# A change to a kernel

A Trainium2 kernel in Tile. Each change is traced through the code before it is run; then its result is given, and at the end why.

## The inputs

From the reference program:

~~~python
D_MODEL = 1024
BATCH = 1
SEQ = 256
DEPTH = 1
RMS_EPS = 1e-6
NEG_INF = -1e30
SSD_EXPAND = 2
SSD_D_INNER = SSD_EXPAND * D_MODEL
SSD_HEAD_DIM = 64
SSD_N_HEADS = SSD_D_INNER // SSD_HEAD_DIM
SSD_N_GROUPS = 8
SSD_D_STATE = 128
SSD_CONV = 4
SSD_CHUNK = 128
SSD_GN = SSD_N_GROUPS * SSD_D_STATE
SSD_CONV_DIM = SSD_D_INNER + 2 * SSD_GN
ATT_HEAD_DIM = 64
ATT_N_HEADS = 16
ATT_WIDTH = ATT_N_HEADS * ATT_HEAD_DIM
MOBA_BLOCK = 256
MOBA_TOPK = 3
ATT_Q_BLOCK = 128
ROPE_THETA = 500000.0
ROT_DIM = ATT_HEAD_DIM // 4
FFN_HIDDEN = 2816
FFN_CONV = 3
IN_SIZES = (SSD_D_INNER, SSD_CONV_DIM, SSD_N_HEADS, ATT_WIDTH, ATT_WIDTH, ATT_WIDTH, 2 * D_MODEL)
IN_DIM = int(sum(IN_SIZES))
IN_OFFSETS = tuple(int(v) for v in np.cumsum(IN_SIZES)[:-1])
kernel_name = "hybrid_ssd_moba_convffn_block"
_drawn_inputs = setup_inputs
def setup_inputs(seed: int = 0) -> dict:
    key = jax.random.key(seed)
    ks = jax.random.split(key, 20)
    f32 = jnp.float32
    def nrm(k, shape, scale):
        return jax.random.normal(k, shape, f32) * scale
    L = DEPTH
    dt0 = jnp.exp(jax.random.uniform(ks[5], (L, SSD_N_HEADS), f32, np.log(1e-3), np.log(1e-1)))
    return {
        "x": nrm(ks[0], (BATCH, SEQ, D_MODEL), 1.0),
        "norm1_w": 1.0 + nrm(ks[1], (L, D_MODEL), 0.02),
        "w_in": nrm(ks[2], (L, D_MODEL, IN_DIM), D_MODEL ** -0.5),
        "b_gate": nrm(ks[3], (L, 2 * D_MODEL), 0.01),
        "ssd_conv_w": nrm(ks[4], (L, SSD_CONV, SSD_CONV_DIM), SSD_CONV ** -0.5),
        "ssd_conv_b": nrm(ks[6], (L, SSD_CONV_DIM), 0.01),
        "ssd_dt_bias": dt0 + jnp.log(-jnp.expm1(-dt0)),
        "ssd_a_log": jnp.log(jax.random.uniform(ks[7], (L, SSD_N_HEADS), f32, 1.0, 16.0)),
        "ssd_d": 1.0 + nrm(ks[8], (L, SSD_N_HEADS), 0.01),
        "ssd_norm_w": 1.0 + nrm(ks[9], (L, SSD_D_INNER), 0.02),
        "w_ssd_proj": nrm(ks[10], (L, SSD_D_INNER, D_MODEL), SSD_D_INNER ** -0.5),
        "w_att_proj": nrm(ks[11], (L, ATT_WIDTH, D_MODEL), ATT_WIDTH ** -0.5),
        "w_out": nrm(ks[12], (L, D_MODEL, D_MODEL), D_MODEL ** -0.5),
        "norm2_w": 1.0 + nrm(ks[13], (L, D_MODEL), 0.02),
        "w_ffn_up": nrm(ks[14], (L, D_MODEL, 2 * FFN_HIDDEN), D_MODEL ** -0.5),
        "ffn_conv_w": nrm(ks[15], (L, FFN_CONV, FFN_HIDDEN), FFN_CONV ** -0.5),
        "ffn_conv_b": nrm(ks[16], (L, FFN_HIDDEN), 0.01),
        "w_ffn_down": nrm(ks[17], (L, FFN_HIDDEN, D_MODEL), FFN_HIDDEN ** -0.5),
        "norm_f_w": 1.0 + nrm(ks[18], (D_MODEL,), 0.02),
    }
def setup_inputs(seed=0):
    import zlib
    import numpy as np
    out = dict(_drawn_inputs(seed))
    spreads = {}
    factors = {'norm1_w': 3.098,
     'b_gate': 8.0,
     'ssd_conv_b': 7.258,
     'ssd_d': 64.0,
     'ssd_norm_w': 5.329,
     'norm2_w': 3.991,
     'ffn_conv_b': 24.192,
     'norm_f_w': 8.43}
    for name, (base, spread) in spreads.items():
        noise = np.random.default_rng([zlib.crc32(name.encode()), seed]).standard_normal(out[name].shape)
        drawn = base * np.exp(spread * noise) if base else spread * noise
        out[name] = __import__('jax').numpy.asarray(drawn.astype(out[name].dtype))
    for name, factor in factors.items():
        out[name] = (out[name] * factor).astype(out[name].dtype)
    return out
~~~

## The kernel

This version passes the check below. Parts that the changes do not touch are left out, as marked.

~~~python
from contextlib import ExitStack
import numpy as np
import concourse.bass as bass
import concourse.tile as tile
from concourse import mybir
F32 = mybir.dt.float32
U16 = mybir.dt.uint16
F32R = mybir.dt.float32r
I32 = mybir.dt.int32
AF = mybir.ActivationFunctionType
ALU = mybir.AluOpType
PSUM = bass.MemoryType.PSUM
DRAM = bass.MemoryType.DRAM
PE_ONLY = {mybir.EngineType.PE}
IN_ORDER = {mybir.EngineType.PE, mybir.EngineType.Activation, mybir.EngineType.DVE}
P = 128
T = 256
D = 1024
KD = D // P
NG = 8
NH = 32
EPS = 1e-6
FH = 2816
NF = FH // P
C_N1, C_N2 = 0, 8
C_NW, C_D = 24, 40
C_CW, C_CB = 56, 184
C_FW, C_FB = 216, 282
C_DTB, C_AL = 304, 336
NPAR = 368
C_ID = 256
C_SEL = C_ID + P
C_MASK = C_SEL + NH
HEAD = [0] + [KD + 512 * k for k in (1, 2, 3, 4, 6, 8)]
WARM = 7
X_TURNED = (2, 4, 6)
BY_DRAM = (1, 6)
def block_kernel(tc, xtok_d, head_d, par_d, nf_d, con_d, rope_d, win_d, wgate_d, bg_d, watt_d, wssd_d, wout_d, wup_d, wdn_d, out_d):
    nc = tc.nc
    st = ExitStack()
    pool = lambda name, bufs=1, **kw: st.enter_context(tc.tile_pool(name=name, bufs=bufs, **kw))
    with st:
        const = pool("const")
        wpool = pool("w")
        pairs = pool("pairs")
        dram = pool("dram", space=DRAM)
        ps_mm = pool("ps_mm", space=PSUM)
        st_s = ExitStack()
        ps_s = st_s.enter_context(tc.tile_pool(name="ps_s", bufs=1, space=PSUM))
        work = pool("work")
        par = const.tile([P, NPAR], F32, name="par")
        con = const.tile([P, C_MASK + 6 * P], F32, name="con")
        rope = const.tile([P, 2, T], F32, name="rope")
        head = const.tile([P, KD + 4 * D], F32, name="head")
        gates = head[:, KD:].rearrange("p (c n) -> p c n", c=2)
        wdt = con[:, 0:C_ID].rearrange("p (k h) -> p k h", h=NH)
        ident = con[:, C_ID:C_SEL]
        sel = con[:, C_SEL:C_MASK]
        masks = con[:, C_MASK:].rearrange("p (a b) -> p a b", b=P)
        mmask = masks[:, 0:3, :]
        amask = masks[:, 3:6, :]
        tri = masks[:, 0, :]
        ones = const.tile([P, P], F32, name="ones")
        nc.vector.memset(ones, 1.0)
        mhalf = const.tile([P, 2], F32, name="mhalf")
        nc.gpsimd.memset(mhalf, -0.5)
        one1 = const.tile([P, 1], F32, name="one1")
        nc.scalar.activation(one1, ones[:, 0:1], AF.Abs_reciprocal_sqrt)
        warm = ps_mm.tile([P, 2, T], F32, tag="mm", bufs=4, name="warm")
        with tc.manual_schedule(engines=PE_ONLY):
            for _ in range(WARM):
                nc.tensor.matmul(warm[:, 0, 0:P], ones, ones, start=True, stop=True)
        def flat(ap):
            return ap.rearrange("p a b -> p (a b)")
        def col(c):
            return par[:, c : c + 1]
        def new_pair(name):
            return pairs.tile([P, 2, T], F32R, tag="pair", bufs=32, name=name)
        def load_raw(src, nk=KD, cuts=((0, KD),)):
            raw = wpool.tile([P, 8, 256], F32, tag="raw", bufs=3, name="raw")
            for k0, k1 in cuts:
                k1 = min(k1, nk)
                nc.sync.dma_start(raw[:, k0:k1], src[:, k0:k1])
            return raw
        def split_high(raw, k0, n):
            hi = wpool.tile([P, 4, 256], F32R, tag="hi", bufs=4, name="hi")
            split_half.hi = nc.scalar.activation(hi[:, :n], raw[:, k0 : k0 + n], AF.Copy)
            return hi
        def split_half(raw, k0, n, hi=None):
            hi = hi or split_high(raw, k0, n)
            split_half.last_hi = split_half.hi_before
            split_half.hi_before = split_half.hi
            lo = wpool.tile([P, 4, 256], F32R, tag="lo", bufs=4, name="lo")
            split_half.lo = nc.vector.tensor_tensor(lo[:, :n], raw[:, k0 : k0 + n], hi[:, :n].bitcast(F32),
                                                    op=ALU.subtract)
            return hi, lo, n
        split_half.hi_before = None
        def split_unit(raw, nk=KD):
            return [split_half(raw, k0, min(4, nk - k0)) for k0 in range(0, nk, 4)]
        seq = []
        for g in range(NG):
            seq += [(win_d[0, g], KD), (win_d[1, g], KD), (win_d[2, g], KD)]
            if g % 2:
                seq += [(win_d[i, j], KD) for i, j in ((3, g // 2), (4, g))[:: -1 if g == NG - 1 else 1] if (i, j) != (3, 0)]
            else:
                seq += [(win_d[4, g], KD)] + [(wgate_d[g // 2, :, b : b + 8], 8) for b in (0, 8)]
        seq += [(wssd_d[h, :, b : b + 8], 8) for h in range(2) for b in (0, 8, 16, 24)]
        seq += [(watt_d[h, :, b : b + 8], 8) for h in range(2) for b in (0, 8)]
        seq += [(wout_d[h, :, b : b + 8], 8) for b in (0, 8) for h in range(2)]
        seq += [(wup_d[f], KD) for f in range(NF)]
        DOWN = ((0, 2), (2, 6), (6, 10), (10, 14), (14, 18), (18, 22))
        seq += [(wdn_d[h, :, 2 * a : 2 * b], 2 * (b - a)) for h in range(2) for a, b in DOWN]
        raws, units = [], []
        def load_to(n):
            while len(raws) < min(n, len(seq)):
                raws.append(load_raw(*seq[len(raws)], cuts=((0, KD),) if raws else ((4, KD), (0, 4))))
        def next_unit():
            i = next_unit.i
            next_unit.i += 1
            load_to(i + 3)
            split_to(i + 2)
            return units[i]
        def split_to(n):
            while len(units) < min(n, len(seq)):
                i = len(units)
                units.append(split_unit(raws[i], seq[i][1]))
        next_unit.i = 0
        def mm_passes(ps, halves, act, passes, first=True, k0=0):
            tiles = [(w, kk) for *w, n in halves for kk in range(n)]
            jobs = [(w, x, k, m) for ws in passes for k in range(len(tiles)) for w, x in ws for m in range(2)]
            with tc.manual_schedule(engines=PE_ONLY):
                for i, (w, x, k, m) in enumerate(jobs):
                    wt, kk = tiles[k]
                    nc.tensor.matmul(ps[:, m, :], wt[w][:, kk, m * P : m * P + P], act[k0 + k][:, x, :],
                                     start=first and i == 0, stop=i == len(jobs) - 1)
        def mm_unit(ps, halves, act, first=True, last=True, k0=0, apart=False):
# ... lines 137 to 144 left out
            with tc.manual_schedule(engines=PE_ONLY):
                for k, m in km:
# ... lines 147 to 149 left out
                    wl = lo[:, kk, m * P : m * P + P]
                    a = first and k == 0 and (m == 0 or apart)
                    z = last and k == nk - 1 and (m == 1 or apart)
                    nc.tensor.matmul(ps[m], wh, xh, start=a, stop=False)
                    nc.tensor.matmul(ps[m], wh, xl, start=False, stop=False)
                    nc.tensor.matmul(ps[m], wl, xh, start=False, stop=z)
        def mm_wide(ps, halves, act, k0=0, nk=KD):
            tiles = [(hi, lo, kk) for hi, lo, n in halves for kk in range(n)]
            with tc.manual_schedule(engines=PE_ONLY):
                for k, (hi, lo, kk) in enumerate(tiles, k0):
                    for m in range(2):
                        nc.tensor.matmul(flat(ps[m]), hi[:, kk, m * P : m * P + P], flat(act[k]), start=(k == 0),
                                         stop=False)
                for k, (hi, lo, kk) in enumerate(tiles, k0):
                    for m in range(2):
                        nc.tensor.matmul(ps[m][:, 1], lo[:, kk, m * P : m * P + P], act[k][:, 0, :], start=False,
                                         stop=(k == nk - 1))
        def mm_halves(ps, halves, act):
            tiles = [(hi, lo, kk) for hi, lo, n in halves for kk in range(n)]
            with tc.manual_schedule(engines=PE_ONLY):
                for m in range(2):
                    for k, (hi, lo, kk) in enumerate(tiles):
                        nc.tensor.matmul(flat(ps[m]), hi[:, kk, m * P : m * P + P], flat(act[k]), start=(k == 0),
                                         stop=False)
                    for k, (hi, lo, kk) in enumerate(tiles):
                        nc.tensor.matmul(ps[m][:, 1], lo[:, kk, m * P : m * P + P], act[k][:, 0, :], start=False,
                                         stop=(k == KD - 1))
        def joined(dst, ps):
            for m in range(2):
                nc.scalar.activation(dst[:, m], ps[m][:, 1], AF.Copy)
                nc.vector.tensor_tensor(dst[:, m], ps[m][:, 0], dst[:, m], op=ALU.add)
        def mm_tok(ps, halves, act, k0, nk, by_token=False, cs=(0, 1), cols=slice(0, 512), apart=False):
            kt = [(hi, lo, kk) for hi, lo, n in halves for kk in range(0, n, 2)]
            order = [(k, c) for k in range(len(kt)) for c in cs]
            if by_token:
                order.sort(key=lambda x: x[1])
            with tc.manual_schedule(engines=PE_ONLY):
                for k, c in order:
                    hi, lo, kk = kt[k]
                    wh, wl = (w[:, kk : kk + 2].rearrange("p a b -> p (a b)")[:, cols] for w in (hi, lo))
                    xh, xl = (act[k0 + k][:, i, c * P : c * P + P] for i in range(2))
                    o = ps[c].rearrange("p a b -> p (a b)")
                    o = o[:, 0 : cols.stop - cols.start] if apart else o[:, cols]
                    nc.tensor.matmul(o, xh, wh, start=(k == 0 if apart else k0 + k == 0), stop=False)
                    nc.tensor.matmul(o, xh, wl, start=False, stop=False)
                    nc.tensor.matmul(o, xl, wh, start=False, stop=(k0 + k == nk - 1))
        def mm_tile():
            return ps_mm.tile([P, 2, T], F32, tag="mm", bufs=4, name="mm")
        def split_pair(dst, src):
            nc.scalar.activation(dst[:, 0, :], src, AF.Copy)
            nc.vector.tensor_tensor(dst[:, 1, :], src, dst[:, 0, :].bitcast(F32), op=ALU.subtract)
        def rms_rstd(y, parts, inv_n, more=None):
            n = y.shape[1]
            v, h, a = (work.tile([P, 2], F32, tag=t, bufs=2, name=t)[:, 0:n] for t in ("rv", "rh", "ra"))
            nc.vector.tensor_scalar(v, parts, inv_n, EPS, op0=ALU.mult, op1=ALU.add)
            if more is not None:
                nc.vector.scalar_tensor_tensor(v, more, inv_n, v, op0=ALU.mult, op1=ALU.add)
            nc.vector.tensor_scalar(y.bitcast(I32), v.bitcast(I32), -0.5, 0x5F3759DF, op0=ALU.mult, op1=ALU.add)
            nc.vector.tensor_scalar(h, v, -0.5, None, op0=ALU.mult)
            for _ in range(3):
                if n == 1:
                    nc.vector.scalar_tensor_tensor(a, y, y, h, op0=ALU.mult, op1=ALU.mult)
                else:
                    nc.vector.tensor_tensor(a, y, y, op=ALU.mult)
                    nc.vector.tensor_tensor(a, a, h, op=ALU.mult)
                nc.vector.scalar_tensor_tensor(y, a, 1.5, y, op0=ALU.add, op1=ALU.mult)
        def rms_stat(sqs, inv_n):
            ps = ps_s.tile([P, 2, T], F32, tag="ss", bufs=2, name="stat")
            jobs = [(sq, ones[:, 0:1]) for sq in sqs]
            with tc.manual_schedule(engines=PE_ONLY):
                for i, (sq, one) in enumerate(jobs):
                    for c in range(2):
                        nc.tensor.matmul(ps[:, 0, c : c + 1], sq[:, c * P : c * P + P], one,
                                         start=(i == 0 and c == 0), stop=(i == len(jobs) - 1 and c == 1))
            y = work.tile([P, 2], F32, tag="ry", bufs=2, name="ry")
            v, a = (work.tile([P, 2], F32, tag=t, bufs=2, name=t) for t in ("rv", "ra"))
            with tc.high_priority():
                nc.scalar.activation(v, ps[:, 0, 0:2], AF.Identity, scale=inv_n, bias=eps)
                nc.gpsimd.tensor_tensor(y, v, mhalf, op=ALU.pow)
                nc.gpsimd.tensor_tensor(a, y, y, op=ALU.mult)
                nc.gpsimd.tensor_tensor(a, a, v, op=ALU.mult)
                nc.gpsimd.tensor_scalar(a, a, -0.5, 1.5, op0=ALU.mult, op1=ALU.add)
                nc.gpsimd.tensor_tensor(y, y, a, op=ALU.mult)
            return y
        def rms_bcast(y):
            pb = ps_s.tile([P, 2, T], F32, tag="ss", bufs=2, name="pb")
            for c in range(2):
                nc.tensor.matmul(pb[:, 0, c * P : c * P + P], y[:, c : c + 1].to_broadcast([P, P]), ident,
                                 start=True, stop=True)
            return pb[:, 0, :]
        def scaled_pairs(name, srcs, ws):
            ps = [new_pair(name) for _ in srcs]
            for p, src, w in zip(ps, srcs, ws):
                nc.scalar.activation(p[:, 0, :], src, AF.Identity, scale=w)
            for p, src, w in zip(ps, srcs, ws):
                nc.vector.scalar_tensor_tensor(p[:, 1, :], src, w, p[:, 0, :].bitcast(F32), op0=ALU.mult,
                                               op1=ALU.subtract)
            return ps
        ssp_st = ExitStack()
        ssp = ssp_st.enter_context(tc.tile_pool(name="ssp", bufs=1))
        st_in = ExitStack()
        inp = st_in.enter_context(tc.tile_pool(name="inp", bufs=1))
        chan = head[:, KD:].rearrange("p (k two n) -> p k two n", k=KD, two=2)
        xk = [chan[:, k, 0] for k in range(KD)]
        vk = [chan[:, k, 1] for k in range(KD)]
        xw = inp.tile([P, KD, T], F32, name="xw")
        sq = inp.tile([P, KD, T], F32, name="sq")
        for a, b in zip(HEAD, HEAD[1:]):
            nc.sync.dma_start(head[:, a:b], head_d[P * a : P * b].rearrange("(p n) -> p n", p=P))
        nc.sync.dma_start(con[:, 0:C_MASK], con_d[:, 0:C_MASK])
        load_to(1)
        nc.sync.dma_start(par, par_d)
        load_to(2)
        nc.sync.dma_start(con[:, C_MASK:], con_d[:, C_MASK:])
        nc.sync.dma_start(rope, rope_d)
        eps = const.tile([P, 1], F32, name="eps")
        mh, root, rr, rstd1 = (work.tile([P, 2], F32, name=n) for n in ("n1mh", "n1r", "n1rr", "rstd1"))
        vt0 = ssp.tile([P, 2, T], F32, tag="vt", bufs=2, name="vt")
        ps_dt = ps_s.tile([P, 2, T], F32, tag="ss", bufs=2, name="ps_dt")
        hn = [new_pair("hn") for _ in range(KD)]
        dtp = inp.tile([P, T], F32, name="dtp")
        hnf = [sq[:, k] for k in range(KD)]
        with tc.manual_schedule(engines=IN_ORDER):
            nc.vector.memset(eps, EPS)
            psv = mm_tile()
            stat = ps_s.tile([P, 2, T], F32, tag="at", bufs=2, name="stat")
            def v_raw(k, c):
                nc.tensor.matmul(psv[:, c, :], xw[:, k, c * P : c * P + P], vk[k], start=(k == 0 and c == 0),
                                 stop=(k == KD - 1 and c == 1))
            def weigh(k):
                nc.vector.tensor_scalar(xw[:, k], xk[k], head[:, k : k + 1], None, op0=ALU.mult)
            def add(a, b):
                nc.vector.tensor_tensor(sq[:, a], sq[:, a], sq[:, b], op=ALU.add)
            def stats():
                for c in range(2):
                    nc.tensor.matmul(stat[:, 0, c : c + 1], sq[:, 0, c * P : c * P + P], ones[:, 0:1], start=(c == 0),
                                     stop=(c == 1))
            for k in range(4):
                nc.scalar.activation(sq[:, k], xk[k], AF.Square)
                weigh(k)
                if k:
                    add(0, k)
            for k in range(4, KD, 2):
                nc.scalar.activation(sq[:, k : k + 2], chan[:, k : k + 2, 0], AF.Square)
                weigh(k)
                weigh(k + 1)
                add(k, k + 1)
                add(0, k)
            for k in range(KD):
                if k == KD - 1:
                    stats()
                for c in range(2):
                    v_raw(k, c)
            nc.scalar.activation(root, stat[:, 0, 0:2], AF.Abs_reciprocal_sqrt, scale=1.0 / D, bias=eps)
            nc.vector.tensor_scalar(mh, stat[:, 0, 0:2], -0.5 / D, -0.5 * EPS, op0=ALU.mult, op1=ALU.add)
            nc.vector.tensor_tensor(rr, root, root, op=ALU.mult)
            nc.vector.tensor_tensor(rr, rr, mh, op=ALU.mult)
            nc.vector.scalar_tensor_tensor(rstd1, rr, 1.5, root, op0=ALU.add, op1=ALU.mult)
            hi0 = split_high(raws[0], 4, 4)
            rb1 = rms_bcast(rstd1)
            for k in range(KD):
                j = NH * (k % 4)
                nc.tensor.matmul(ps_dt[j : j + NH, 0, :], wdt[:, k], xw[:, k], start=(k < 4), stop=(k >= KD - 4))
            psbc = mm_tile()
            def normed(k):
                nc.vector.tensor_tensor(hnf[k], xw[:, k], rb1, op=ALU.mult)
            def high(k):
                return nc.scalar.activation(hn[k][:, 0, :], hnf[k], AF.Copy).ins
            def low(k):
                return nc.vector.tensor_tensor(hn[k][:, 1, :], hnf[k], hn[k][:, 0, :].bitcast(F32), op=ALU.subtract).ins
            for k in range(4):
                normed(k)
                for m in range(2):
                    nc.tensor.matmul(psbc[:, m], raws[0][:, k, m * P : m * P + P], hnf[k], start=(k == 0 and m == 0),
                                     stop=False)
            nc.scalar.activation(dtp, ps_dt[:, 0, :], AF.Copy)
            for k in range(4, KD):
                normed(k)
                high(k)
            half0 = split_half(raws[0], 4, 4, hi0)
            for k in range(4, KD):
                low(k)
            ps_dt2 = ps_s.tile([P, 2, T], F32, tag="at", bufs=2, name="ps_dt2")
            for c in range(2):
                nc.tensor.matmul(ps_dt2[:, 0, c * NH : c * NH + NH], dtp[:, c * P : c * P + P], sel, start=True, stop=True)
            mm_passes(psbc, [half0], hn, ([(0, 0)], [(1, 0)], [(0, 1)]), first=False, k0=4)
            for c in range(2):
                nc.scalar.activation(vt0[:, c], psv[:, c], AF.Identity, scale=rstd1[:, c : c + 1])
            for k in range(4):
                high(k)
            units += [None, []]
            for k in range(4):
                low(k)
            for k in (0, 4):
                units[1].append(split_half(raws[1], k, 4))
            hn_end = (split_half.hi.ins, split_half.lo.ins)
        with tc.issue_after(hn_end[0]):
            for a, b in ((C_NW, C_D), (C_CW, C_FW)):
                nc.scalar.activation(par[:, a:b], par[:, a:b], AF.Copy, scale=0.5)
        def conv_silu(dst, src, cts):
            accs = [work.tile([P, T], F32, tag="cacc", bufs=4, name="cacc") for _ in range(2)]
            w = lambda m, j: col(C_CW + 4 * cts[m] + j)
            for m in range(2):
                nc.scalar.activation(accs[m], src[:, m], AF.Identity, bias=col(C_CB + cts[m]), scale=w(m, 3))
            for m in range(2):
                acc = accs[m]
                for s in (1, 2, 3):
                    nc.vector.scalar_tensor_tensor(acc[:, s:], src[:, m, : T - s], w(m, 3 - s), acc[:, s:],
                                                   op0=ALU.mult, op1=ALU.add)
                th = work.tile([P, T], F32, tag="tanh", bufs=2, name="th")
                nc.scalar.activation(th, acc, AF.Tanh)
                nc.vector.scalar_tensor_tensor(dst[:, m], th, 1.0, acc, op0=ALU.add, op1=ALU.mult)
        S = [dict() for _ in range(NG)]
        S[0]["vt"] = S[1]["vt"] = vt0
        yatt = [None] * 8
        yn = [None] * 16
        def u_bc(g):
            hv = next_unit()
            bc = S[g]["bc"] = ssp.tile([P, 2, T], F32, tag="bc", bufs=1, name="bc")
            if g > 1:
                ps = [mm_tile(), mm_tile()]
                mm_halves(ps, hv, hn)
                joined(bc, ps)
                ps = bc
            elif g:
                ps = mm_tile()
                mm_unit(ps, hv, hn)
            else:
                ps = psbc
            conv_silu(bc, ps, (16 + g, 24 + g))
        def u_x(g):
            hv = next_unit()
            xs = S[g]["xs"] = ssp.tile([P, 2, T], F32, tag="xs", bufs=2, name="xs")
            if g > 1:
                ps = [mm_tile(), mm_tile()]
                mm_halves(ps, hv, hn)
                joined(xs, ps)
                S[g]["x_ps"] = xs
                return
            ps = S[g]["x_ps"] = mm_tile()
            if g:
                mm_unit(ps, hv, hn)
            else:
                mm_passes(ps, hv, hn, ([(0, 0), (0, 1)], [(1, 0)]))
        def load_acs(g):
            acsB = S[g]["acsB"] = ssp.tile([P, 4, T], F32, tag="acsB", bufs=1, name="acsB")
            nc.gpsimd.dma_start(acsB, acsT_d[4 * g : 4 * g + 4, :].partition_broadcast(P))
        def u_qk(g):
            hv = next_unit()
            def conv_x():
                with tc.issue_after(split_half.lo.ins):
                    conv_silu(S[g]["xs"], S[g]["x_ps"], (2 * g, 2 * g + 1))
            if g < 2:
                conv_x()
            ps = [mm_tile(), mm_tile()]
            for i in range(2):
                mm_wide(ps, hv[i : i + 1], hn, k0=4 * i)
            raw = atp.tile([P, 2, T], F32, tag="qkraw", bufs=1, name="qkraw")
            for m in range(2):
                S[g]["qk_copy"] = nc.scalar.activation(raw[:, m], ps[m][:, 1], AF.Copy)
            for m in range(2):
                nc.vector.tensor_tensor(raw[:, m], ps[m][:, 0], raw[:, m], op=ALU.add)
            if g != 1:
                split_to(next_unit.i + 2)
            if g > 1:
                conv_x()
            S[g]["qk_raw"] = raw
        def turn_qk(g):
            raw = S[g]["qk_raw"]
            qk = S[g]["qk"] = atp.tile([P, 2, T], F32, tag="qk", bufs=2, name="qk")
            cosb = rope[:, 0:1, :].to_broadcast([P, 2, T])
            sn = atp.tile([P, 2, T], F32, tag="qksin", bufs=1, name="qksin")
            sinb = rope[:, 1:2, :].to_broadcast([P, 2, T])
            with tc.issue_after(split_half.lo.ins):
                nc.vector.tensor_tensor(qk, raw, cosb, op=ALU.mult)
                S[g]["qk_turn"] = nc.vector.tensor_tensor(sn, raw, sinb, op=ALU.mult)
            nc.gpsimd.dma_start(qk[48:80:2], sn[49:80:2], accum_op=ALU.add)
            nc.gpsimd.dma_start(qk[49:80:2], sn[48:80:2], accum_op=ALU.add)
        def u_v(g):
            hv = next_unit()
            ps = mm_tile()
            with tc.manual_schedule(engines=PE_ONLY):
                k = 0
                for hi, lo, n in hv:
                    for kk in range(n):
                        for c in range(2):
                            xh, xl = (hn[k][:, i, c * P : c * P + P] for i in range(2))
                            nc.tensor.matmul(ps[:, c, :], xh, hi[:, kk], start=(k == 0 and c == 0), stop=False)
                            nc.tensor.matmul(ps[:, c, :], xh, lo[:, kk], start=False, stop=False)
                            nc.tensor.matmul(ps[:, c, :], xl, hi[:, kk], start=False, stop=(k == KD - 1 and c == 1))
                        k += 1
            vt = S[g - 1]["vt"] = S[g]["vt"] = ssp.tile([P, 2, T], F32, tag="vt", bufs=2, name="vt")
            nc.scalar.activation(vt, ps, AF.Copy)
        def u_z(g, between=None):
            hv = next_unit()
            zt = S[g]["zt"] = ssp.tile([P, 2, T], F32, tag="zt", bufs=2, name="zt")
            if g < 2:
                ps = mm_tile()
                mm_unit(ps, hv[:1], hn, last=False)
                if between:
                    between()
                mm_unit(ps, hv[1:], hn, first=False, k0=4)
                S[g]["z_tanh"] = nc.scalar.activation(zt, ps, AF.Tanh, scale=0.5)
                nc.vector.scalar_tensor_tensor(flat(zt), flat(zt), 1.0, flat(ps), op0=ALU.add, op1=ALU.mult)
                return
            ps = [mm_tile(), ps_s.tile([P, 2, T], F32, tag="at", bufs=2, name="mm")]
            for i in range(2):
                mm_wide(ps, hv[i : i + 1], hn, k0=4 * i)
            zw = atp.tile([P, 2, T], F32, tag="zw", bufs=1, name="zw")
            for m in range(2):
                nc.scalar.activation(zt[:, m], ps[m][:, 1], AF.Copy)
            for m in range(2):
                nc.vector.tensor_tensor(zt[:, m], ps[m][:, 0], zt[:, m], op=ALU.add)
            S[g]["z_tanh"] = nc.scalar.activation(zw, zt, AF.Tanh, scale=0.5)
            nc.vector.scalar_tensor_tensor(flat(zt), flat(zw), 1.0, flat(zt), op0=ALU.add, op1=ALU.mult)
        def s_cb(g):
            bc = S[g]["bc"]
            pcb = ps_s.tile([P, 4, P], F32, tag="ss", bufs=2, name="pcb")
            nc.tensor.matmul(flat(pcb[:, 0:2]), bc[:, 0, 0:P], bc[:, 1, :], start=True, stop=True)
            nc.tensor.matmul(pcb[:, 2], bc[:, 0, P:T], bc[:, 1, P:T], start=True, stop=True)
            cb = ssp.tile([P, 3, P], F32, tag="cb", bufs=1, name="cb")
            nc.vector.tensor_tensor(cb, pcb[:, 0:3], mmask, op=ALU.mult)
            S[g]["cb"] = cb
        def s_mx(g, behind):
            acsB, cb = S[g]["acsB"], S[g]["cb"]
            mx = S[g]["mx"] = ssp.tile([P, 4, 3, P], F32, tag="mx", bufs=1, name="mx")
            with tc.issue_after(behind.ins):
                for r in range(4):
                    h = 4 * g + r
                    for c, b in ((0, 0), (1, 2)):
                        nc.scalar.activation(mx[:, r, b], acsB[:, r, c * P : c * P + P], AF.Relu, scale=-1.0,
                                             bias=acs[:, c, h : h + 1])
                    nc.scalar.activation(mx[:, r, 1], acsB[:, r, P:T], AF.Exp, bias=alm[:, h : h + 1])
                nc.scalar.activation(mx[:, :, 0:3:2], mx[:, :, 0:3:2], AF.Exp, scale=-1.0)
            m2 = mx.rearrange("p h b l -> p h (b l)")
            nc.vector.tensor_tensor(m2, m2, flat(cb)[:, None, :].to_broadcast([P, 4, 3 * P]), op=ALU.mult)
        def s_xt(g):
            xs = S[g]["xs"]
            xt = S[g]["xt"] = ssp.tile([P, 2, 4, 64], F32, tag="xt", bufs=1, name="xt")
            dts = dt[:, :, 4 * g : 4 * g + 4][:, :, :, None].to_broadcast([P, 2, 4, 64])
            if g not in X_TURNED:
                pxt = ps_s.tile([P, 2, T], F32, tag="at", bufs=2, name="pxt")
                for c in range(2):
                    for m in range(2):
                        nc.tensor.transpose(pxt[:, c, m * P : m * P + P], xs[:, m, c * P : c * P + P], ident)
                nc.vector.tensor_tensor(xt, pxt.rearrange("p c (h d) -> p c h d", h=4), dts, op=ALU.mult)
                return
            xt2 = xt.rearrange("p c h d -> p (c h d)").bitcast(U16)
            turned = work.tile([P, 8, 2 * NH], F32, tag="dtw", name="turned")
            with tc.issue_after(split_half.hi.ins):
                nc.scalar.activation(xt2.rearrange("p (two n) -> p two n", two=2), halves(xs), AF.Copy)
            nc.sync.dma_start_transpose(flat(turned).bitcast(U16).rearrange("p (a b) -> p a b", b=P), xt2)
            S[g]["turned"] = flat(turned).bitcast(U16).rearrange("p (i m c b) -> p i c m b", i=2, m=2, c=2)
            S[g]["dts"] = dts
        def s_xt_end(g):
            xt = S[g]["xt"]
            o = xt.rearrange("p c h d -> p (c h d)").bitcast(U16).rearrange("p (c m b two) -> p two c m b", c=2, m=2, two=2)
            with tc.issue_after(split_half.hi.ins):
                for i in range(2):
                    nc.scalar.activation(o[:, i], S[g]["turned"][:, i], AF.Copy)
            with tc.issue_after(split_half.lo.ins):
                nc.vector.tensor_tensor(xt, xt, S[g]["dts"], op=ALU.mult)
        def s_y(g):
            xs, xt, mx, zt = (S[g][n] for n in ("xs", "xt", "mx", "zt"))
            py = ps_s.tile([P, 2, T], F32, tag="ss", bufs=2, name="py")
# ... lines 515 to 522 left out
            yg = S[g]["yg"] = ssp.tile([P, 2, T], F32, tag="yg", bufs=2, name="yg")
# ... lines 524 to 526 left out
            nc.vector.tensor_tensor(yg, yg, zt, op=ALU.mult)
            nc.scalar.activation(sqy, yg, AF.Square, scale=0.5)
            nc.vector.tensor_tensor(sqy[:, 0], sqy[:, 0], sqy[:, 1], op=ALU.add)
        def s_st(g):
            sqy = S[g]["sqy"]
            ry = S[g]["ry"] = rms_stat([sqy[:, 0]], 1.0 / 256)
            if BY_DRAM[0] <= g < BY_DRAM[1]:
                rd = dram.tile([P, 2], F32, tag="rd", bufs=2, name="rd")
                nc.gpsimd.dma_start(rd, ry)
                S[g]["rb"] = sqy[:, 1].rearrange("p (t c) -> p c t", c=2)
                nc.gpsimd.dma_start(sqy[:, 1], rd.rearrange("p c -> (p c)").partition_broadcast(P))
        def s_pb(g):
            by_dram = "rb" in S[g]
            rb = S[g]["rb"] if by_dram else rms_bcast(S[g]["ry"])
            yg = S[g]["yg"]
            for m in range(2):
                y = yg[:, m].rearrange("p (c t) -> p c t", c=2) if by_dram else yg[:, m]
                with tc.issue_after(S[g + 2]["qk_turn"].ins) if by_dram else ExitStack():
                    nc.vector.scalar_tensor_tensor(y, y, col(C_NW + 2 * g + m), rb, op0=ALU.mult, op1=ALU.mult)
                p = new_pair("yn")
                split_pair(p, yg[:, m])
                yn[2 * g + m] = p
        def a_s(g):
            qk = S[g]["qk"]
            S[g]["pr"] = []
            s_pss = [ps_s.tile([P, 4, P], F32, tag="at", bufs=2, name="s_ps") for _ in range(2)]
# ... lines 553 to 557 left out
            for j in range(2):
                s_ps = s_pss[j]
                pr = atp.tile([P, 3, P], F32, tag="pr", bufs=2, name="pr")
                sm = atp.tile([P, 8], F32, tag="sm", bufs=4, name="sm")
# ... lines 562 to 573 left out
            if g < NG - 1:
                S[g]["pt"] = [atp.tile([P, 3, P], F32, tag="pt", bufs=2, name="pt") for _ in range(2)]
# ... lines 576 to 580 left out
        def halves(t):
            return flat(t).bitcast(U16).rearrange("p (n two) -> p two n", two=2)
        def apart(t):
            return flat(t).bitcast(U16).rearrange("p (two n) -> p two n", two=2)
        def a_t(g):
            if g < NG - 1:
                with tc.issue_after(S[g + 1]["z_tanh"].ins):
                    for pr, pt in zip(S[g]["pr"], S[g]["pt"]):
# ... lines 589 to 591 left out
            for j in range(2):
                pt_ps = ps_s.tile([P, 4, P], F32, tag="at", bufs=2, name="pt_ps")
                for b in range(3):
                    nc.tensor.transpose(pt_ps[:, b], S[g]["pr"][j][:, b], ident)
                pt = atp.tile([P, 3, P], F32, tag="pt", bufs=2, name="pt")
                nc.scalar.activation(pt, pt_ps[:, 0:3], AF.Copy)
                S[g]["pt"].append(pt)
        def a_o(g):
            pts, vt = S[g]["pt"], S[g]["vt"]
            po = ps_s.tile([P, 2, T], F32, tag="ss", bufs=2, name="po")
            with tc.manual_schedule(engines=PE_ONLY):
                for c in range(2):
                    for j in range(2):
                        o = po[64 * j : 64 * j + 64, 0, :] if c == 0 else po[64 * j : 64 * j + 64, 0, P:T]
                        rhs = flat(pts[j][:, 0:2]) if c == 0 else pts[j][:, 2]
                        vc = (2 * (g % 2) + j) * 64
                        nc.tensor.matmul(o, vt[:, c, vc : vc + 64], rhs, start=(c == 0), stop=(c == 1))
            p = new_pair("yatt")
            split_pair(p, po[:, 0, :])
            yatt[g] = p
        dtw = work.tile([P, 8, 2 * NH], F32, tag="dtw", name="dtw")
        dt = const.tile([P, 2, NH], F32, name="dt")
        acs = const.tile([P, 2, NH], F32, name="acs")
        alm = const.tile([P, NH], F32, name="alm")
        acsT_d = dram.tile([NH, T], F32, name="acsT_d")
        acsT = work.tile([NH, T], F32, name="acsT")
        nega = work.tile([P, NH], F32, name="nega")
# ... lines 619 to 640 left out
        def dt_sums():
            ps_a = ps_s.tile([P, 2, T], F32, tag="ss", bufs=2, name="ps_a")
            nc.tensor.matmul(ps_a[:, 0, 0 : 2 * NH], tri, dtw[:, 3], start=True, stop=True)
            nc.tensor.matmul(ps_a[:, 0, 2 * NH : 3 * NH], ones, dtw[:, 3, 0:NH], start=True, stop=True)
            with tc.high_priority():
                nc.scalar.activation(flat(acs), ps_a[:, 0, 0 : 2 * NH], AF.Copy)
                nc.vector.tensor_tensor(alm, ps_a[:, 0, 2 * NH : 3 * NH], acs[:, 0, :], op=ALU.subtract)
        def dt_turn():
            ps_t = ps_s.tile([P, 2, T], F32, tag="ss", bufs=2, name="ps_t")
            for c in range(2):
                nc.tensor.transpose(ps_t[0:NH, 0, c * P : c * P + P], acs[:, c, :], ident)
            with tc.high_priority():
                nc.scalar.activation(acsT, ps_t[0:NH, 0, :], AF.Copy)
                nc.scalar.dma_start(acsT_d, acsT)
        st.enter_context(tc.manual_schedule(engines=PE_ONLY))
        with tc.issue_after(hn_end[0]), tc.issue_after(hn_end[1]):
            u_bc(0)
        with tc.high_priority(), tc.issue_after(hn_end[0]), tc.issue_after(hn_end[1]):
            dt_chain()
        u_x(0)
        st_in.close()
        st_at = ExitStack()
        atp = st_at.enter_context(tc.tile_pool(name="atp", bufs=1))
        def u_gate(j):
            cols = slice(512 * j, 512 * j + 512)
            ps = [mm_tile(), mm_tile()]
            for k0 in (0, 4):
                hv = next_unit()
                mm_tok(ps, hv[:1], hn, k0, KD)
                yield
                mm_tok(ps, hv[1:], hn, k0 + 2, KD)
                if not k0:
                    yield
            for c in range(2):
                gt = gates[:, c, cols]
                nc.vector.tensor_tensor(gt, flat(ps[c]), gt, op=ALU.add)
                nc.scalar.activation(gt, gt, AF.Tanh, scale=0.5)
            yield
        def small_1(g):
            if 0 <= g - 1 < NG:
                s_y(g - 1)
                a_s(g - 1)
            if 0 <= g - 2:
                a_o(g - 2)
            if 2 < g < NG and "rb" not in S[g - 2]:
                s_pb(g - 2)
        def small_2(g):
            if g < NG:
                s_cb(g)
                if g:
                    s_mx(g, S[g]["qk_copy" if g == NG - 1 else "z_tanh"])
                if g not in X_TURNED:
                    s_xt(g)
            if 0 <= g - 1:
                s_st(g - 1)
                a_t(g - 1)
            if g == NG:
                s_pb(g - 2)
        def late_pb(g):
            if g >= 2 and "rb" in S[g - 2]:
                s_pb(g - 2)
        for g in range(NG):
            if g:
                u_bc(g)
                if g - 1 in X_TURNED:
                    s_xt_end(g - 1)
                if g == 1:
                    s_mx(0, split_half.last_hi)
                u_x(g)
                small_1(g)
                load_acs(g)
            u_qk(g)
            if g % 2 == 0:
                cols = slice(256 * g, 256 * g + 512)
                for c in range(2):
                    with tc.issue_after(hn_end[1]):
                        bg = nc.gpsimd.dma_start(gates[:, c, cols], bg_d[cols].partition_broadcast(P))
                    tc.keep_in_program_order(bg)
            if g == 0:
                u_z(g, dt_sums)
                dt_turn()
                turn_qk(g)
                gate = u_gate(0)
                next(gate)
                load_acs(0)
                next(gate)
                next(gate)
                small_2(g)
                next(gate)
            elif g == NG - 1:
                u_z(g)
                turn_qk(g)
                small_2(g)
                u_v(g)
            elif g % 2:
                if g > 1:
                    u_v(g)
                u_z(g)
                small_2(g)
                turn_qk(g)
                late_pb(g)
            else:
                u_z(g)
                gate = u_gate(g // 2)
                next(gate)
                s_xt(g)
                next(gate)
                small_2(g)
                turn_qk(g)
                late_pb(g)
                next(gate)
                if g == 2:
                    s_pb(0)
                next(gate)
        small_1(NG)
        late_pb(NG - 1)
        pss = [mm_tile(), mm_tile()]
        mm_tok(pss, next_unit(), yn, 0, 16)
        small_2(NG)
        mm_tok(pss, next_unit(), yn, 4, 16)
        s_pb(NG - 1)
        a_o(NG - 1)
        mm_tok(pss, next_unit(), yn, 8, 16)
        mm_tok(pss, next_unit(), yn, 12, 16, by_token=True)
        st_at.close()
        ssp_st.close()
        late = pool("late")
        half = lambda t, h: t[:, 512 * h : 512 * h + 512]
        mt = late.tile([P, 2, D], F32, name="mt")
        def gated(dst, ps, c, j):
            nc.vector.scalar_tensor_tensor(dst, half(gates[:, c], j), 1.0, flat(ps[c]), op0=ALU.add, op1=ALU.mult)
        for h in range(2):
            if h:
                pss = [mm_tile(), mm_tile()]
                for k0 in (0, 4, 8, 12):
                    mm_tok(pss, next_unit(), yn, k0, 16, by_token=(k0 == 12))
            for c in range(2):
                gated(half(mt[:, c], h), pss, c, h)
        x2 = late.tile([P, 2, D], F32, name="x2")
        nc.scalar.dma_start(x2, xtok_d)
        nfb = late.tile([P, D], F32, name="nfb")
        nc.scalar.dma_start(nfb, nf_d.partition_broadcast(P))
        def turned(src, q):
            pst = ps_s.tile([P, 2, T], F32, tag="at", bufs=2, name="pst")
            for m in range(2):
                for c in range(2):
                    i = 2 * q + m
                    nc.tensor.transpose(pst[:, m, c * P : c * P + P], src[:, c, i * P : i * P + P], ident)
            return pst
        merged = []
        def turn_merged(h):
            for q in (2 * h, 2 * h + 1):
                pst = turned(mt, q)
                for m in range(2):
                    p = new_pair("merged")
                    split_pair(p, pst[:, m])
                    merged.append(p)
        for h in range(2):
            ps = [mm_tile(), mm_tile()]
            mm_tok(ps, next_unit(), yatt, 0, KD)
            if h:
                turn_merged(0)
            mm_tok(ps, next_unit(), yatt, 4, KD, by_token=True)
            for c in range(2):
                m = half(mt[:, c], h)
                t1 = late.tile([P, 512], F32, tag="t1", bufs=2, name="t1")
                gated(t1, ps, c, 2 + h)
                nc.vector.tensor_tensor(m, t1, m, op=ALU.add)
        ss2 = late.tile([P, 2, 2], F32, name="ss2")
        def square_sum(dst, src):
            junk = late.tile([P, 512], F32, tag="junk", bufs=2, name="junk")
            nc.scalar.activation(junk[:, : src.shape[1]], src, AF.Square, accum_out=dst)
        xw2 = [None] * KD
        def transposed(h):
            for q in (2 * h, 2 * h + 1):
                pst = turned(x2, q)
                xw2[2 * q : 2 * q + 2] = scaled_pairs("xw2", [pst[:, m] for m in range(2)],
                                                      [col(C_N2 + 2 * q + m) for m in range(2)])
        def add_x2(ps, h):
            for c in range(2):
                x = half(x2[:, c], h)
                nc.vector.scalar_tensor_tensor(x, ps[c].rearrange("p a b -> p (a b)"), 0.5, x, op0=ALU.mult, op1=ALU.add)
            for c in range(2):
                square_sum(ss2[:, c, h : h + 1], half(x2[:, c], h))
        pso = [[mm_tile(), ps_s.tile([P, 2, T], F32, tag="ss", bufs=2, name="mm")], [mm_tile(), mm_tile()]]
        mm_tok(pso[0], next_unit(), merged, 0, KD)
        turn_merged(1)
        mm_tok(pso[1], next_unit(), merged, 0, KD)
        mm_tok(pso[0], next_unit(), merged, 4, KD, by_token=True)
        add_x2(pso[0], 0)
        hv = next_unit()
        mm_tok(pso[1], hv, merged, 4, KD, cs=(0,))
        transposed(0)
        mm_tok(pso[1], hv, merged, 4, KD, cs=(1,))
        add_x2(pso[1], 1)
        rb2 = late.tile([P, 1, T], F32, name="rb2")
        act = []
        first = []
        for f in range(2):
            hv, ps = next_unit(), mm_tile()
            mm_unit(ps, hv[:1], xw2, last=False)
            first.append((hv, ps))
            if f == 0:
                transposed(1)
                ry = late.tile([P, 2], F32, name="ry2")
                rms_rstd(ry, ss2[:, :, 0], 1.0 / D, more=ss2[:, :, 1])
        up = None
        for f in range(NF):
            ab = work.tile([P, 2, T], F32, tag="ab", bufs=2, name="ab")
            if f < 2:
# ... lines 851 to 856 left out
            else:
# ... lines 858 to 860 left out
                hv, ps = next_unit(), up.tile([P, 2, 2, T], F32, tag="up", bufs=2, name="up")
# ... lines 862 to 867 left out
            acc = work.tile([P, T], F32, tag="cacc", bufs=4, name="facc")
            th = work.tile([P, T], F32, tag="tanh", bufs=2, name="fth")
# ... lines 870 to 878 left out
        rstd3 = late.tile([P, 2], F32, name="rstd3")
        ss3 = late.tile([P, 2, 4], F32, name="ss3")
        fin = late.tile([P, 2, 4], F32, name="fin")
        xo = mt
        nc.scalar.activation(fin[:, 0, 3:4], th[:, 0:1], AF.Abs_reciprocal_sqrt, scale=0.0, bias=eps)
        def add_x3(ps, c, a, b):
            x = x2[:, c, a:b]
            nc.vector.scalar_tensor_tensor(x, ps, ry[:, c : c + 1], x, op0=ALU.mult, op1=ALU.add)
        def square3(c, i, a, b):
            square_sum(ss3[:, c, i : i + 1], x2[:, c, a:b])
        def weighed(eng, c, a, b):
            eng.tensor_tensor(xo[:, c, a:b], x2[:, c, a:b], nfb[:, a:b], op=ALU.mult)
        def mean3(c, i):
            m, part = fin[:, c, 0:1], ss3[:, c, i : i + 1]
            if i:
                nc.vector.scalar_tensor_tensor(m, part, 1.0 / D, m, op0=ALU.mult, op1=ALU.add)
            else:
                nc.vector.tensor_scalar(m, part, 1.0 / D, EPS, op0=ALU.mult, op1=ALU.add)
        def root3(c, i):
            nc.vector.tensor_scalar(fin[:, c, 1:2], fin[:, c, 0:1], -0.5, None, op0=ALU.mult)
            nc.scalar.activation(fin[:, c, 2:3], ss3[:, c, i : i + 1], AF.Abs_reciprocal_sqrt, scale=1.0 / D,
                                 bias=fin[:, c, 0:1])
        def rstd_3(c, i):
            mh, r, h = (fin[:, c, n : n + 1] for n in (1, 2, 3))
            nc.vector.scalar_tensor_tensor(h, ss3[:, c, i : i + 1], -0.5 / D, mh, op0=ALU.mult, op1=ALU.add)
            nc.vector.scalar_tensor_tensor(h, r, r, h, op0=ALU.mult, op1=ALU.mult)
            nc.vector.scalar_tensor_tensor(rstd3[:, c : c + 1], h, 1.5, r, op0=ALU.add, op1=ALU.mult)
        def finished(c, cuts):
            for i, (a, b) in enumerate(zip(cuts, cuts[1:])):
                x, r = xo[:, c, a:b], rstd3[:, c : c + 1]
                if i:
                    nc.vector.tensor_scalar(x, x, r, None, op0=ALU.mult)
                else:
                    nc.scalar.activation(x, x, AF.Identity, scale=r)
                (nc.sync if i or not c else nc.scalar).dma_start(out_d[:, c, a:b], x)
        ps = [mm_tile(), mm_tile()]
        for k0, _ in DOWN:
# ... lines 916 to 957 left out
def _layout(i):
# ... lines 959 to 980 left out
    turn = np.r_[np.arange(16, 64), pairs, 64 + pairs, np.arange(80, P)]
    units = np.zeros((5, NG, 256), np.int64)
    for g in range(NG):
        units[0, g] = np.r_[ox + 2048 + g * P + a, ox + 3072 + g * P + a]
        units[1, g] = ox + 256 * g + b
# ... lines 986 to 989 left out
    def tiles(wm, cols):
        n = cols.shape[0]
        return rows(wm[:, cols.reshape(-1)].reshape(-1, P, n, 256).transpose(2, 1, 0, 3))
    def tiles512(wm):
        n = wm.shape[1] // 512
        return rows(wm.reshape(-1, P, n, 512).transpose(2, 1, 0, 3)).reshape(n, P, -1, 256)
# ... lines 996 to 1002 left out
    head = np.concatenate([vec(f["norm1_w"][0]), head.reshape(P, 4 * D)], axis=1)
    head = np.concatenate([rows(head[:, a:b]).reshape(-1) for a, b in zip(HEAD, HEAD[1:])])
    wdt = w[:, odt : odt + NH].reshape(KD, P, NH).transpose(1, 0, 2).reshape(P, KD * NH)
    eye = np.eye(P, dtype=np.float32)
    con = np.concatenate([wdt, eye, np.tile(eye[:NH, :NH], (4, 1)), con.reshape(P, 6 * P)], axis=1)
# ... lines 1008 to 1015 left out
    return [
# ... lines 1017 to 1021 left out
        ("rope", rope),
        ("win", tiles(w, cols).reshape(5, NG, P, KD, 256)),
        ("wgate", tiles512(w[:, og : og + 2 * D])),
        ("bg", f["b_gate"][0]),
# ... lines 1026 to 1031 left out
def kernel(**inputs):
# ... lines 1033 to 1036 left out
    for name, a in _layout(inputs):
        a = np.ascontiguousarray(a)
        arrays[f"in_{name}_dram"] = a
        args.append(nc.dram_tensor(f"in_{name}_dram", a.shape, mybir.dt.from_np(a.dtype), kind="ExternalInput").ap())
    args.append(nc.dram_tensor("out_0_dram", (P, 2, D), F32, kind="ExternalOutput").ap())
# ... lines 1042 to 1047 left out
~~~

## The check

Each version is built for the chip and then run in the instruction-level simulator with its race detector on. The run must end, and the outputs must be finite and agree with the reference within bounds. A version can fail by a data race, a semaphore race, a deadlock, NaN or inf, wrong values, a read of memory that it has not written, or a refusal by the build. The simulator fills memory that was never written with NaN and refuses most reads of bytes that still belong to an earlier tile. Tile gives a tile its slot at its first write; tiles of one tag take their slots in the order in which the code first writes them, while other ready work may be reordered; a deadlock over slots is found when the kernel is built. The race detector takes semaphore waits and drains, with what follows from them, as order. Queue order serves between TensorE's matmuls and transposes, except in the row-tile case below; on another engine it does not order a compute instruction's write after an earlier compute instruction's read, whatever the distance. It also counts as data races, when nothing orders them, two engines on one PSUM bank and 32-partition quadrant, reads included; two matmuls from different row tiles of one tiling mode into one bank and quadrant; and two Pool instructions in which different Q7 cores both read or both write the same 16 partitions, the cores being counted from each operand's start partition. A wait on an engine's compute instruction covers its earlier compute instructions. Most reads of SBUF or PSUM bytes last written under another tensor's name are refused, padding included.

## Change 1, to the kernel above

~~~diff
--- before.py
+++ after.py
@@ -31,7 +31,7 @@
 C_ID = 256
 C_SEL = C_ID + P
 C_MASK = C_SEL + NH
-HEAD = [0] + [KD + 512 * k for k in (1, 2, 3, 4, 6, 8)]
+HEAD = [0] + [KD + 512 * k for k in range(1, KD + 1)]
 WARM = 7
 X_TURNED = (2, 4, 6)
 BY_DRAM = (1, 6)
@@ -284,17 +284,11 @@
                 for c in range(2):
                     nc.tensor.matmul(stat[:, 0, c : c + 1], sq[:, 0, c * P : c * P + P], ones[:, 0:1], start=(c == 0),
                                      stop=(c == 1))
-            for k in range(4):
+            for k in range(KD):
                 nc.scalar.activation(sq[:, k], xk[k], AF.Square)
                 weigh(k)
                 if k:
                     add(0, k)
-            for k in range(4, KD, 2):
-                nc.scalar.activation(sq[:, k : k + 2], chan[:, k : k + 2, 0], AF.Square)
-                weigh(k)
-                weigh(k + 1)
-                add(k, k + 1)
-                add(0, k)
             for k in range(KD):
                 if k == KD - 1:
                     stats()
@@ -399,7 +393,8 @@
             def conv_x():
                 with tc.issue_after(split_half.lo.ins):
                     conv_silu(S[g]["xs"], S[g]["x_ps"], (2 * g, 2 * g + 1))
-            if g < 2:
+            early = g < 2 or g == NG - 1
+            if early:
                 conv_x()
             ps = [mm_tile(), mm_tile()]
             for i in range(2):
@@ -411,7 +406,7 @@
                 nc.vector.tensor_tensor(raw[:, m], ps[m][:, 0], raw[:, m], op=ALU.add)
             if g != 1:
                 split_to(next_unit.i + 2)
-            if g > 1:
+            if not early:
                 conv_x()
             S[g]["qk_raw"] = raw
         def turn_qk(g):
@@ -731,6 +726,7 @@
                 u_z(g)
                 turn_qk(g)
                 small_2(g)
+                late_pb(g)
                 u_v(g)
             elif g % 2:
                 if g > 1:
@@ -753,7 +749,6 @@
                     s_pb(0)
                 next(gate)
         small_1(NG)
-        late_pb(NG - 1)
         pss = [mm_tile(), mm_tile()]
         mm_tok(pss, next_unit(), yn, 0, 16)
         small_2(NG)
~~~

### Trace

1. The diff, hunk by hunk.
 - `HEAD` goes from 7 bounds (6 pieces) to 9 bounds (8 pieces). It touches the load of `head`, the packing of `head_d` and the DMA count on `nc.sync`.
 - The statistics loop now takes k = 0..7 singly: one Square per k, `weigh(k)`, `add(0, k)`. It touches `sq`, `xw` and `head`.
 - `u_qk`: `conv_x()` for g = 7 moves ahead of the wide matmuls. It touches `xs`, and tags `cacc` (4) and `tanh` (2).
 - The second `u_qk` test becomes `if not early`.
 - `late_pb(g)` enters the g = 7 branch, between `small_2(g)` and `u_v(g)`.
 - `late_pb(NG - 1)` after `small_1(NG)` is removed. These two touch `yg`, the `sqy` view held as `rb`, and tag `pair` (32).

2. The bounds of `HEAD`. The new list is 0, 520, 1032, 1544, 2056, 2568, 3080, 3592, 4104, and `head` is `KD + 4 * D` = 4104 columns wide, so the last bound is exact. The loader reads `head_d[P * a : P * b]` as `(p n)`, while the host packs `rows(head[:, a:b]).reshape(-1)` over the same `zip(HEAD, HEAD[1:])`. Could host and kernel disagree? Both loops read the one constant, so each piece stays p-major at the same offset. The widths 520 and 512 already occurred. The total array size is unchanged.

3. Coverage of `head` before its reads. `chan[:, k]` occupies columns 8+512k to 8+512(k+1). For k = 0, piece 0 also brings the weight columns 0..7 that `head[:, k : k + 1]` reads. For k = 4 the piece is 2056..2568, for k = 7 it is 3592..4104. Every column is written by a DMA under the name `head`, and Tile makes the readers wait on it. Two more DMAs on `nc.sync` have disjoint destinations, so no order between them is needed; the waits are generated per DMA.

4. The sum of squares. First trip: Square writes `sq[:, 0]`, and no add follows. k = 1: `add(0, 1)` gives s0+s1. k = 4: `sq[:, 0]` holds s0..s3 and gains s4. k = 7: it gains s7 and is complete. The old loop summed pairs first, so only the fp32 rounding order changes, on positive terms. All eight `sq` slices are written, as are all eight `xw` slices, by `weigh(k)` inside the same loop.

5. Does the IN_ORDER region stall? ACT runs eight Squares, each waiting on one DMA piece. DVE runs `weigh(k)` then `add(0, k)`, which waits for Square k. PE runs `v_raw(k, c)` after `weigh(k)`, and `stats()` before the trip k = 7. No instruction of an earlier position waits for one of a later position on another engine, so no cycle forms.

6. Reuse of `sq` as `hnf`. `normed(k)` on DVE writes `sq[:, k]`, which `add(0, k)` read earlier on DVE. Queue order would not serve for a write after a read there. Is there another order? `normed` needs `rb1`, a PE result from `rstd1`, which needs `root` from ACT, which needs `stat`, whose matmul reads `sq[:, 0]` after `add(0, 7)`. That is the last add, so waiting on it covers all earlier DVE reads. The same chain puts the write to `sq[:, 0]` after the `stats()` read, and the adds come after every Square. The hazard is closed.

7. The early `conv_x` at g = 7. `next_unit()` in `u_qk(7)` for unit i runs `split_to(i + 2)`, so `split_half.lo` is the last half of unit i+1. With 4 `lo` slots and two halves a unit, that tile takes slots of unit i-1, which is `u_x(7)`. Its matmuls come earlier in PE order, and `small_1(7)` comes after them. Could the new order edge close a loop? DVE work of `conv_x` follows that split, the split needs the `u_x(7)` matmuls only, and nothing of `u_x(7)` needs `conv_x`. There is no loop. The edge is in fact looser than before, when `split_to(next_unit.i + 2)` had already traced the split of unit i+2, which needs the qk matmuls themselves.

8. Data of that convolution. For g = 7, `u_x` set `S[g]["x_ps"] = xs` after `joined(xs, ps)`, so source and destination are one written tile. `conv_silu` builds both `accs` from `src` before `dst[:, m]` is written, and the taps for m read only `src[:, m]`. The next reader is `s_y(7)`/`s_xt(7)`, both later. `cacc` is taken by `u_bc(7)` (two), then `xs` (two), then the FFN: the first-write order within `cacc` and `tanh` is the same as before. `qkraw`, `hi` and `lo` also keep their orders.

9. Does exactly one `conv_x` run per g? g = 0, 1, 7: first test. g = 2..6: `not early`. Each runs once, so `xs` is convolved neither twice nor never.

10. The moved `late_pb`. `small_2(g)` calls `s_st(g - 1)`, and `rb` exists for groups 1..5. At g = 7, `late_pb(7)` finds `rb` in S[5] and calls `s_pb(5)`. It asks for `S[7]["qk_turn"]`, which `turn_qk(7)` sets two lines earlier, so the key exists. `rb` was filled by the gpsimd DMAs traced in `small_2(6)`; `yg` 5 by `s_y(5)` in `small_1(6)`. The allocation lines of `sqy` are left out, but the read now comes earlier relative to `sqy` 7 than before.

11. Slots around `s_pb(5)`. `yg` has 2 slots; `yg` 7, first written in `small_1(8)`, takes that of `yg` 5. Formerly `s_pb(5)` was traced after that write; now the release is traced before it. For `pair`, hn 8 + yn 16 + yatt 8 = 32 equals bufs, so exchanging the allocation of yn 10 and 11 with yatt 6 waits on no slot. No PE instruction is in the by-DRAM path, so PE order is unaltered.

12. Does any consumer miss its pairs? `yn[10]` and `yn[11]` are read by `mm_tok(pss, next_unit(), yn, 8, 16)`, after the loop. `s_pb(6)` still comes from `small_2(8)`, `s_pb(7)` by name. Each group is scaled once.

13. Could the `issue_after(qk_turn)` edge stall `u_v(7)`? `qk_turn` needs the qk sums and the `lo` split current then; `qksin` (1 slot) needs the accumulate DMAs of group 6. None depends on `u_v(7)` beyond splits whose slots are freed by `u_z(7)` or earlier matmuls. That holds because `turn_qk(7)` follows `u_z(7)`, whose `next_unit` split only unit i+1 of that point.

14. Weighing. No fault was found. The riskiest new access is the single-slice rewriting of `sq` by `normed`, closed by the chain through `stats()` and `rms_bcast(rstd1)`; the riskiest reorder is `s_pb(5)`, closed by `turn_qk(g)` standing before `late_pb(g)`. The forecast is a pass, with the residue of doubt in slot scheduling and left-out lines.

Verdict before the run: it passes the check (chance of passing: 92 in 100).

### Result

The version passed the check. It also gave the right result on a Trainium2 chip.

## Why change 1 passed

A near version deadlocked:

~~~text
DeadlockException: Deadlock detected!
Tile yg_3748 (needed by I-3749, InstTensorScalarPtr from kernel.py::521) is waiting for a slot of tag 'yg' (without tag= or offset=, a tile's tag is its name) of pool 'ssp' (bufs=2); all of that tag's slots are held by yg_2981, yg_3442.
Tile hi_3937 (needed by I-3938, InstActivation from kernel.py::87) is waiting for a slot of tag 'hi' (without tag= or offset=, a tile's tag is its name) of pool 'w' (bufs=4); all of that tag's slots are held by hi_3795, hi_3799, hi_3878, hi_3882.
[cut]
~~~

From that version to this one:

~~~diff
--- before.py
+++ after.py
@@ -727,4 +727,5 @@
                 turn_qk(g)
                 small_2(g)
+                late_pb(g)
                 u_v(g)
             elif g % 2:
@@ -752,5 +753,4 @@
         mm_tok(pss, next_unit(), yn, 0, 16)
         small_2(NG)
-        late_pb(NG - 1)
         mm_tok(pss, next_unit(), yn, 4, 16)
         s_pb(NG - 1)
~~~

The most delicate place is where `s_pb(5)`, called through `late_pb`, stands. It reads `yg` 5, and `yg` has two slots, so `yg` 7, first written in `s_y(7)`, needs that slot.

The near version called `late_pb(NG - 1)` after `small_2(NG)`. There `s_st(7)` places a matmul that needs `yg` 7, and the following `s_pb(6)` places `rms_bcast` behind it on TensorE. `s_pb(6)` also first writes its `new_pair` tiles ahead of those of `s_pb(5)`. Tiles of one tag are first written in code order, a rule given with the check. So `s_pb(5)` waits for `s_pb(6)`, that waits for the `s_st(7)` matmul, that for `yg` 7, and that for the slot that `s_pb(5)` must release.

The message shows `yg_3748` waiting while `yg_2981` and `yg_3442`, likely groups 5 and 6, hold both slots. The waiting `hi_3937` fits a stalled TensorE. The `pair` link is likely: the printed message does not name that tag.

The passing version calls `late_pb(g)` before `u_v(g)`, ahead of `s_y(7)` and `s_pb(6)`. The earlier kernel was protected by calling it before `small_2(NG)`.

The trace in hindsight. The forecast was right. Step 11 decided it in part: it saw that the release of `yg` 5 is now traced before the write of `yg` 7, and that `pair` needs 8 + 16 + 8 = 32 slots. It compared only with `yatt` 6 and never with the pairs of `s_pb(6)`, whose first-write order makes the cycle. Step 14 closes the reorder by `qk_turn`, which guards only the key and the issue edge. It also calls the rewriting of `sq` by `normed` a new access, but the diff leaves `normed` as it was.

Step 13 is false in "`next_unit` split only unit i+1": `u_qk(7)` had already run `split_to(next_unit.i + 2)`, covering the unit of `u_v(7)`, so `u_z(7)` splits nothing new. Its conclusion stands.

Step 10 leaned on the left-out `sqy` lines. The result settles the doubt over slots and left-out lines.

To carry over. When a call that releases a slot is moved, check every tag it first writes: a tile of the same tag written earlier in the code may depend, through TensorE order, on the very slot that the call must release, even if its own tag has free slots.
